# A change to a kernel

A Trainium2 kernel in raw Bass. Each change is traced through the code before it is run; then its result is given, and at the end why.

## The inputs

From the reference program:

~~~python
D_MODEL = 2048
BATCH = 1
SEQ = 256
DEPTH = 2
MIX_WIDTH = D_MODEL
A_HEAD_DIM = 64
A_WIDTH = 3 * D_MODEL // 8
A_Q_HEADS = A_WIDTH // A_HEAD_DIM
A_KV_HEADS = A_Q_HEADS // 3
A_GROUP = A_Q_HEADS // A_KV_HEADS
A_KV_WIDTH = A_KV_HEADS * A_HEAD_DIM
WINDOW = 128
ATTN_BLOCK = 128
ROPE_THETA = 500000.0
ROT_DIM = A_HEAD_DIM // 4
B_WIDTH = D_MODEL // 4
B_CONV_WIDTH = 31
C_HEAD_DIM = 128
C_HEADS = (MIX_WIDTH - A_WIDTH - B_WIDTH) // C_HEAD_DIM
C_WIDTH = C_HEADS * C_HEAD_DIM
C_CONV_WIDTH = 4
CHUNK = 64
EPS = 1e-6
MAX_POS_OFFSET = 4096
COL_SPLITS = (A_WIDTH, A_KV_WIDTH, A_KV_WIDTH, A_WIDTH,
              2 * B_WIDTH, B_WIDTH,
              3 * C_WIDTH, C_HEADS, C_HEADS, C_WIDTH)
IN_COLS = sum(COL_SPLITS)
EXPAND = 2
D_INNER = EXPAND * D_MODEL
PLE_DIM = 256
N_MIXERS = 2
POOL_WINDOWS = (2, 4, 8, 16)
N_POOL_GROUPS = len(POOL_WINDOWS)
POOL_GROUP_DIM = D_INNER // N_POOL_GROUPS
LRU_HEADS = 16
LRU_BLOCK = D_INNER // LRU_HEADS
CONV_WIDTH = 4
def setup_inputs(seed=0):
    out = dict(first_inputs(seed))
    for name, value in second_inputs(seed + 1).items():
        if name != "x":
            out[name + "_2"] = value
    return out
def setup_inputs(seed=0):
    import zlib
    import numpy as np
    out = dict(_drawn_inputs(seed))
    spreads = {}
    factors = {'norm_w': 2.894,
     'q_norm_w': 8.0,
     'k_norm_w': 8.0,
     'sinks': 18.051,
     'b_conv_b': 5.075,
     'b_ln_w': 8.0,
     'b_ln_b': 8.0,
     'b_pw_b': 6.482,
     'c_onorm_w': 5.056,
     'conv_b_2': 26.952,
     'lru_ba_2': 194.001,
     'lru_bx_2': 64.0,
     'g_ple_in_2': 32.84,
     'g_pre_2': 6.934,
     'g_post_2': 8.0,
     'pool_b_2': 8.0,
     'pool_scale_2': 8.0,
     'lru_wa_2': 4.732,
     'g_ple_out_2': 8.0}
    for name, (base, spread) in spreads.items():
        noise = np.random.default_rng([zlib.crc32(name.encode()), seed]).standard_normal(out[name].shape)
        drawn = base * np.exp(spread * noise) if base else spread * noise
        out[name] = __import__('jax').numpy.asarray(drawn.astype(out[name].dtype))
    for name, factor in factors.items():
        out[name] = (out[name] * factor).astype(out[name].dtype)
    return out
~~~

## The kernel

This version passes the check below. Parts that the changes do not touch are left out, as marked.

~~~python
import numpy as np
import concourse.bass as bass
from concourse import mybir
from contextlib import ExitStack
F32 = mybir.dt.float32
F32R = mybir.dt.float32r
I32 = mybir.dt.int32
ALU = mybir.AluOpType
ACT = mybir.ActivationFunctionType
AX = mybir.AxisListType
T = 256
NRAW = 5
NSPL = 4
SPLIT = ("w_in", "w_vba", "w_out", "w_in_2", "w_out_2", "w_ple_gate_2", "w_ple_2", "pool_w_2", "lru_w")
SLOT = 2048
WARM = 8
# ... lines 17 to 23 stand in the diff
def piece(i):
    return range(sum(PIECES[:i]), sum(PIECES[:i + 1]))
def plan():
    ch = []
    def cols(name, l, c0, n, nkt=16, step=4):
        for k in range(0, nkt, step):
            ch.append((name, l, k, min(step, nkt - k), c0, n))
    for i in range(NP):
        ch.append(("w_in", 0, piece(i)[0], PIECES[i], 2048, 512))
    for l in range(2):
# ... lines 34 to 49 left out
        for part, gs in ((early, (0, 1)), (soon, (0, 1)), (early + soon, (2,)), (soon + late, (3,))):
            for g in gs:
                for k, n in part:
                    ch.append(("w_out", l, k, n, 512 * g, 512))
# ... lines 54 to 57 left out
    def o(l, g):
        for i in range(4):
            for k in (0, 4):
                ch.append(("w_out_2", l, 8 * g + k, 4, 512 * i, 512))
    def pool(g):
        for i in range(2):
            for k in (0, 4):
# ... lines 65 to 73 stand in the diff
    for g in range(4):
        z(0, g, 0), z(0, g, 1)
        if g > 0:
            o(0, g - 1)
        pool(g)
        if g < 3:
            u(0, g + 1, 0), u(0, g + 1, 1)
    for k in (0, 4):
# ... lines 82 to 87 stand in the diff
            z(1, n // 2, n % 2)
            u(1, (n + 1) // 2, (n + 1) % 2)
        if n in (2, 4):
            o(1, n // 2 - 1)
# ... lines 92 to 95 left out
    for k in (0, 4):
        for i in range(4):
            ch.append(("w_out_2", 1, 24 + k, 4, 512 * i, 512))
    post(1)
    return ch
# ... lines 101 to 107 left out
    up = lambda m: ((i[:, None] // m) == (i[None, :] // m)) & ((i[:, None] % m) < m // 2) & ((i[None, :] % m) >= m // 2)
# ... lines 109 to 135 left out
def column_table():
    at, n = {}, 0
    const = const_columns()
    for name in table_order():
        at[name] = n
        n += const[name].shape[1] if name in const else int(np.prod(SHAPE[name])) // (128 if name in CHAN else 1)
    return at, n
class Signals:
    def __init__(self, nc, ctx):
        self.sem = {n: ctx.enter_context(nc.semaphore("s_" + n)) for n in SEMS}
        self.count = {}
        self.at = {}
        self.bank = {}
        self.final = False
    def up(self, name, *key, by=1):
        self.count[name] = self.count.get(name, 0) + by
        if not self.final:
            assert not key or (name, key) not in self.at, (name, key)
            self.at[name, key] = self.count[name]
        return self.sem[name], by
    def to(self, name, *key):
        return self.sem[name], self.at[name, key] if self.final else 1
    def has(self, name, *key):
        return (name, key) in self.at
# ... lines 160 to 168 left out
    def wait_ge(self, sem, value):
        if self.seen.get(id(sem), 0) < value:
            self.seen[id(sem)] = value
            self.e.wait_ge(sem, value)
def rest(n):
    for _ in range(n):
        yield
def sides_of():
# ... lines 177 to 180 left out
    def pump():
        for g in list(active):
            move(g)
    def finish(g):
        while g in active:
            move(g)
    def begin(g, first=False):
# ... lines 188 to 194 stand in the diff
    split_at = [c for c in range(NCH) if chunks[c][0] in SPLIT]
    split_no = {c: s for s, c in enumerate(split_at)}
    ctx = ExitStack()
    with ctx:
# ... lines 199 to 205 left out
        WH = ctx.enter_context(nc.sbuf_tensor("WH", [128, NSPL, SLOT], F32R))
# ... lines 207 to 219 left out
        O = over("O", 0, [128, 2, 2048])
# ... lines 221 to 225 left out
        E = over("E", 14336, [128, 2, 2048])
        PS = ctx.enter_context(nc.psum_tensor("PS", [128, 4096], F32))
        K = Signals(nc, ctx)
        up, to = K.up, K.to
# ... lines 230 to 238 left out
            return Q[:, 4096 + off:4096 + off + n]
        def quad(ap):
            return ap.rearrange("p (u c) -> p u c", u=4)
        def pair(ap):
# ... lines 243 to 249 stand in the diff
                return PS[:, 2048 * (g % 2) + 512 * b:2048 * (g % 2) + 512 * b + 512]
            if g in LAST_G:
                return PS[:, 1024 * (g % 4) + 512 * b:1024 * (g % 4) + 512 * b + 512]
            return PS[:, 1024 * (g % 2) + 512 * b:1024 * (g % 2) + 512 * b + 512]
        def sums(g, b, k):
            v = PS[:, 2048 * (g % 2) + 1024 * b:2048 * (g % 2) + 1024 * b + 1024]
            return v.rearrange("p (i k t) -> p i k t", i=2, k=2)[:, :, k, :]
        def sbank(*key):
            i = K.bank.get(key, 0)
            return PS[:, 2048 + 512 * i:2560 + 512 * i]
# ... lines 260 to 276 left out
        CFT = sc(16950, 1024)
# ... lines 278 to 285 left out
        PTL = over("PTL", 21760, [128, 2, 256], F32R)
        PTH = nc.alloc_sbuf_tensor_at("PTH", [128, 2, 256], F32R, offset=q_at - 4 * 512)
        ZT = Q[:, 8192:10240].rearrange("p (i c) -> p i c", i=8)
        PU, PA, PB = (Q[:, 18432 + 1088 * k:19520 + 1088 * k].rearrange("p (i c) -> p i c", i=4) for k in range(3))
# ... lines 290 to 305 left out
        def hl_of(n, kt):
            return ("norm_v", n, "hl", kt | 1 if n in (1, 2) and kt < 12 else kt)
# ... lines 308 to 313 left out
        count = {}
        for c, ch in enumerate(chunks):
            count[ch[0], ch[1]] = c
        za_end = {}
        for c, (name, l, k0, nk, c0, n) in enumerate(chunks):
            if name == "w_in" and c0 == 1792:
                za_end[l] = c
        out_end = [count["w_out", l] for l in range(2)]
# ... lines 322 to 328 stand in the diff
            if name == "w_out" and c0 == 1536:
                free_h[l + 1, k0] = c
        H_END = {1: out_end[0], 2: out_end[1], 3: pool_end, 4: gate_end[0], 5: lru_end}
        def load_x(e, i):
            ks = piece(i)
            e.dma_start(X0[:, ks.start:ks.stop, :], xT_d[:, 256 * ks.start:256 * ks.stop].rearrange(
                "p (k t) -> p k t", t=256)).then_inc(*up(f"xt{i}", by=16))
        def sync(e, w):
            K_slot = [0]
            off = 0
            for c, (name, l, k0, nk, c0, n) in enumerate(chunks):
                if c == NP + 4:
                    e.dma_start(TB[:, NM:], tab[:, NM:]).then_inc(*up("tab", by=16))
                if c == NP:
                    e.dma_start(TB[:, NH:NM], tab[:, NH:NM]).then_inc(*up("near", by=16))
                    e.dma_start(POSI[:, 0:2], pos_d).then_inc(*up("pos", by=16))
                if c >= NRAW:
                    w.wait_ge(*to("chunk", c - NRAW))
                m = nk * n
                e.dma_start(W[:, c % NRAW, 0:m], wall[off:off + 128 * m].rearrange("(p f) -> p f", p=128)).then_inc(
                    *up(f"w{c % NRAW}", c, by=16))
                off += 128 * m
                if c == 0:
                    e.dma_start(TB[:, 0:NH], tab[:, 0:NH]).then_inc(*up("head", by=16))
# ... lines 353 to 355 left out
            for g in range(4):
                w.wait_ge(*to("x_v", "end", 1, g))
                e.dma_start(ov[:, :, 512 * g:512 * g + 512], X[:, :, 512 * g:512 * g + 512]).then_inc(
                    *up("out", g, by=16))
            w.wait_ge(*to("out", 3))
        def tensor(e, w):
            begin, pump, finish = sides_of()
# ... lines 363 to 366 left out
            def side(key, *free):
# ... lines 368 to 372 left out
                K.bank[key] = i
                return PS[:, 2048 + 512 * i:2560 + 512 * i]
            def released(g):
                before = (g - 3, g - 2) if g in (POOL_G[1], LRU_G[1]) else (g - 2,)
                if g in range(LAST_G.start, LAST_G.stop + 2):
                    before = ((LRU_G[-2], LRU_G[-2], LRU_G[-1], LRU_G[-1]) + tuple(LAST_G))[g - LAST_G.start:][:1]
                for ev in ("ev_a", "ev_v"):
                    for k in before:
                        if K.has(ev, k):
                            w.wait_ge(*to(ev, k))
                if g in (POOL_G[0], LRU_G[0]):
# ... lines 384 to 386 left out
            class Group:
                def __init__(self, src, ready, ncols, mode, nk):
# ... lines 389 to 391 left out
                    self.bank = [bank(self.g, b) for b in range(ncols // 128 if mode == "wide" else 2)]
                def feed(self, kts=None, col=0, half=None, hi_first=False):
# ... lines 394 to 396 left out
                    name, l, k0, nk, c0, n = chunks[c]
# ... lines 398 to 407 left out
                    kts = range(k0, k0 + nk) if kts is None else kts
                    for kl, kt in enumerate(kts):
# ... lines 410 to 417 left out
                        if hi_first:
                            passes = ((hi, x[0]), (lo, x[0]), (hi, x[1]))
                            w.wait_ge(*to("norm_a", 0, "hh", kt))
                        for n_p, (wt, s) in enumerate(passes):
# ... lines 422 to 436 left out
                            if end and half is None:
                                i.then_inc(*up("chunk", c))
                            elif end:
                                i.then_inc(*up("half", *half))
# ... lines 441 to 445 left out
                def wide(self):
                    c = here["c"]
                    name, l, k0, nk, c0, n = chunks[c]
# ... lines 449 to 452 left out
                    for n_p, (part, wt) in enumerate(order):
# ... lines 454 to 456 left out
                        for kl in range(nk):
# ... lines 458 to 465 left out
                            if n_p == 1 and kl == nk - 1:
                                i.then_inc(*up("chunk", c))
# ... lines 468 to 471 left out
                def halves(self, l):
                    c = here["c"]
                    name, _, k0, nk, c0, n = chunks[c]
# ... lines 475 to 477 left out
                    for j in range(2):
# ... lines 479 to 483 left out
                        i.then_inc(*(up("chunk", c) if j else up("half", "t0", l)))
# ... lines 485 to 527 left out
            def factors():
                w.wait_ge(*to("near"))
# ... lines 530 to 561 left out
            def delta_net(l):
# ... lines 563 to 588 left out
                def blocks(k):
                    for u in range(6 * k, 6 * k + 6):
                        for r, rows in enumerate((lo, hi)):
                            at = slice(64 * (u % 6), 64 * (u % 6) + 64)
                            near, wide = slice(64 * u, 64 * u + 64), slice(128 * u + 64 * r, 128 * u + 64 * r + 64)
# ... lines 594 to 812 left out
            def block1(l):
# ... lines 814 to 852 left out
                gc.feed()
                turn(n, 0, "ev_v", g16)
                gc.feed()
# ... lines 856 to 858 left out
                for k in SOON:
                    gd.feed()
                    if k == 0:
                        turn(n, 2, "ev_v", g16 + 2)
            def out_part(l, g, halves=1):
                if l == 0:
                    def ready(kt):
                        return [("y_v", "pool", g, (kt - 8 * g) // 4)]
                else:
                    def ready(kt):
                        n = 2 * g + (kt - 8 * g) // 4
                        return [("y_v", "lru", n, (kt % 4) // 2 if n == 7 else 0)]
                for hf in range(halves):
                    for i in range(4):
                        Group(lambda kt: YS[:, kt - 8 * g], ready, 512, "tm",
                              8 // halves).all()
            def pool_layer():
                assert here["g"] + 1 == POOL_G[0]
# ... lines 877 to 883 left out
                for g in range(4):
# ... lines 885 to 888 left out
                    for i in range(2):
                        Group(lambda kt: D[:, kt], lambda kt: [("d_v", g, kt // 4)], 512, "wide",
# ... lines 891 to 894 left out
            def lru_layer():
                def gates(n):
                    c = here["c"]
                    hi, lo = (v[:, i, :].rearrange("p (k n) -> p k n", k=8)
                              for v, i in ((WH, split_no[c] % NSPL), (WL, c % NRAW)))
# ... lines 900 to 904 left out
                    for k0 in (0, 4):
                        for kl in range(2):
                            for h in range(2):
                                uh, ul = UH[:, 2 * h + kl, :], UL[h][:, kl, :]
                                for n_p, (wt, s) in enumerate(((lo, uh), (hi, ul), (hi, uh))):
                                    for j in range(2):
                                        i = mm(bank(g, k0 // 2 + h)[:, 256 * j:256 * j + 256],
                                               wt[:, k0 + 2 * h + kl, 128 * j:128 * j + 128], s,
                                               start=(kl == 0 and n_p == 0 and j == 0), stop=(kl == 1 and n_p == 2))
                        if k0 == 0:
                            i.then_inc(*up("half", "gate", n))
                        else:
                            i.then_inc(*up("chunk", c))
# ... lines 918 to 923 stand in the diff
                opening(4, *((i, "x_v", "end", 0, i) for i in (2, 3)))
                for n in range(8):
                    if n < 7:
                        proj(4, 512, "wide")
                        proj(4, 512, "wide")
                    if n in (2, 4):
                        out_part(1, n // 2 - 1)
                    gates(n)
                    if n == 6:
# ... lines 933 to 942 stand in the diff
                for i in range(2):
                    proj(n, 512, "tm")
                g = Group(from_h, lambda kt: [hl_of(n, kt)], 512, "tm", 16)
                for _ in range(3):
                    g.feed()
                g.halves(l)
            w.wait_ge(*to("warm"))
            for i in range(WARM):
                mm(PS[:, 3968:4096], RBT[:, 0:128], RBT[:, 128:256])
# ... lines 952 to 957 left out
        def scalar(e, w):
            begin, pump, finish = sides_of()
            here = {"c": 0, "g": 0}
            past = []
            def act(o, a, f, *sig, lag=0, **k):
                if len(past) > lag:
                    w.wait_ge(*past[-1 - lag])
                sig = sig or ("step_a",)
                e.activation(o, a, f, **k).then_inc(*up(*sig))
                past.append((K.sem[sig[0]], K.count[sig[0]]))
            def lnexp():
                e.preload_act_table_set(LNEXP)
            def high(c):
# ... lines 971 to 974 left out
                if s >= NSPL:
                    w.wait_ge(*to("chunk", split_at[s - NSPL]))
                e.activation(WH[:, s % NSPL, 0:m], W[:, c % NRAW, 0:m], ACT.Copy).then_inc(*up("hi", c))
            def tick(again=False):
                if not again:
                    high(here["c"] + NSPL - 1)
                    here["c"] += 1
                for _ in range(4):
                    pump()
            def group(n):
                for _ in range(n):
                    tick()
                here["g"] += 1
                w.wait_ge(*to("chunk", here["c"] - 1))
# ... lines 989 to 1002 left out
            def first_sums(dst, g, *ready):
                for r in ready:
                    w.wait_ge(*to(*r))
                for b in range(2):
                    act(dst(b), sums(g, b, 0), ACT.Copy, *(("ev_a", g) if b else ()), lag=b)
            def skip(n):
                for _ in range(n):
                    tick()
# ... lines 1011 to 1019 left out
            def upper(n, i):
                if n:
                    w.wait_ge(*to("chunk", H_END[n]))
                for k in (4 * i, 4 * i + 2):
                    turned(n, k, HH, "hh")
            def entry(n):
                def upper_of(k, after):
                    w.wait_ge(*to("chunk", free_h[n, after]))
# ... lines 1028 to 1057 left out
            def taps(l, i, n, g):
                yield
                if l:
                    w.wait_ge(*to("saved", l))
# ... lines 1062 to 1175 left out
            def attention(l):
# ... lines 1177 to 1186 left out
                for k in range(5):
                    dst = QT[:, 512 * k:512 * k + 512] if k < 3 else KT2[:, 512 * (k - 3):512 * (k - 3) + 512]
# ... lines 1189 to 1223 left out
                e.dma_start(X[:, :, :], xs_d if l else xv_d).then_inc(*up("back", l, by=16))
                yield
            xs_d, xv_d = (v.rearrange("(t p) c -> p t c", t=2) for v in (xsave, xin))
            def block1(l):
                if l:
# ... lines 1229 to 1233 left out
                    e.dma_start(xs_d, X[:, :, :]).then_inc(*up("saved", l, by=16))
                else:
                    for i in range(NP):
# ... lines 1237 to 1241 left out
                        if i == 0:
                            w.wait_ge(*to("head"))
# ... lines 1244 to 1253 left out
                if l:
                    tick()
# ... lines 1256 to 1264 left out
                for t in range(2):
                    act(AV[:, 256 * t:256 * t + 256], bank(g, t)[:, 0:256], ACT.Copy, *(("ev_a", g) if t else ()),
# ... lines 1267 to 1278 left out
                for i in range(2):
                    g = group(4)
                    for t in range(2):
                        act(qv[:, t, 512 * i:512 * i + 512], bank(g, t), ACT.Copy, *(("ev_a", g) if t else ()),
# ... lines 1283 to 1287 left out
                for k in (10, 12):
                    w.wait_ge(*to("dn_v", l, "y"))
                    act(YC[:, k - 10:k - 8, 0, :], Y[:, k:k + 2, :], ACT.Copy, "y_a", l, k, lag=k // 2 - 5)
                skip(1)
                group(2)
                def ysplit(k, lag, *ready):
                    w.wait_ge(*to(*ready))
                    act(HH[:, k:k + 2, :], Y[:, k:k + 2, :], ACT.Copy, "y_a", l, k, lag=lag)
# ... lines 1296 to 1298 left out
                for _ in range(6):
                    tick()
# ... lines 1301 to 1303 left out
                for _ in range(4):
                    tick()
# ... lines 1306 to 1310 left out
            def out_part(l, g, halves=1):
                for hf in range(halves):
                    for i in range(4):
                        if g == 3 and hf == halves - 1:
                            if i == 0:
                                finish(here["last"])
                                w.wait_ge(*(to("y_v", "lru", 7, 1) if l else to("y_v", "pool", 3, 1)))
# ... lines 1318 to 1323 stand in the diff
                        if g == 3 and hf == halves - 1:
                            sumsq(3 + 4 * l, i, JUNK, O, ("ev_v", gi))
            def load_pt(l):
                e.dma_start(Q[:, 21760:22272], pT_d[:, 512 * l:512 * l + 512]).then_inc(*up("pT", l, by=16))
            def upper_pt(l):
                w.wait_ge(*to("pT", l))
                act(PTH[:, :, :], PT, ACT.Copy, "u_a", "pT", l)
            def load_gain(l, i):
                cs = slice(512 * i, 512 * i + 512)
                e.dma_start(GP[:, cs], gpost_d[l:l + 1, cs].to_broadcast([128, 512])).then_inc(
                    *up(f"gpost{i}", l, by=16))
            def load_last_gain(l):
                e.dma_start(GL, gplo_d[l:l + 1, :].to_broadcast([128, 2048])).then_inc(*up("gple", l, by=16))
            def pool_layer():
                def windows(g, i):
                    for _ in range(3):
                        yield
                    w.wait_ge(*to("d_v", "src", g, i))
                    if g:
                        w.wait_ge(*to("chunk", mix_end[g - 1]))
                    src = (PA, PB)[g % 2]
                    act(DH[:, 4 * i:4 * i + 4, :], src[:, :, 16:272], ACT.Copy, "u_a", "d", g, i)
                    yield
                def load_u(g):
                    for i in range(2):
                        if (g, i) == (0, 0):
                            tick()
# ... lines 1351 to 1353 left out
                            tick()
                            load_pt(0)
                            tick()
                            skip(1)
                        else:
                            gi = group(4)
                            finish(here["win"])
                            first_sums(lambda b: PU[:, 2 * b:2 * b + 2, 16:272], gi,
                                       ("d_v", g, 0) if i else ("d_v", g - 1, 1))
# ... lines 1363 to 1365 left out
                for g in range(4):
                    if g == 1:
                        upper_pt(0)
                    for i in range(2):
                        gi = group(4)
                        first_sums(lambda b: ZT[:, 4 * i + 2 * b:4 * i + 2 * b + 2, :], gi,
                                   *([("y_v", "pool", g - 1, 1)] if g else []))
# ... lines 1373 to 1377 left out
                    for i in range(2):
# ... lines 1379 to 1382 left out
                        if g:
                            w.wait_ge(*to("chunk", oend))
                        act(YH[:, 4 * i:4 * i + 4, :], ZT[:, 4 * i:4 * i + 4, :], ACT.Copy, "y_a", "pool", g, i)
# ... lines 1386 to 1390 left out
            def lru_layer():
                def evict_gates(n, gi):
                    if n > 1:
                        w.wait_ge(*to("y_v", "lru", n - 2, 0))
                    for k, (dst, bias) in enumerate(((LRU[n % 2][0], "lru_ba_2"), (LRU[n % 2][1], "lru_bx_2"))):
                        if k:
                            w.wait_ge(*to("chunk", gate_chunk[n]))
                        else:
                            w.wait_ge(*to("half", "gate", n))
                        for j in range(4):
                            act(dst[:, 256 * j:256 * j + 256],
                                bank(gi, 2 * k + j // 2)[:, 256 * (j % 2):256 * (j % 2) + 256], ACT.Sigmoid,
                                *((("ev_a", gi) if k else ("u_a", "r", n)) if j == 3 else ()),
                                bias=tb(bias, 4 * n + j), scale=1.0, lag=min(4 * k + j, 3))
                def chain(n):
# ... lines 1406 to 1424 left out
                    for k in range(parts):
                        j0 = 4 * (n % 2) + m * k
                        w.wait_ge(*to("z_v", n, k))
                        if n > 1 and k == 0 and n // 2 > 0:
# ... lines 1429 to 1434 stand in the diff
                upper(4, 2)
                for i in range(2):
                    sumsq(6, i, JUNK, X, ("x_v", "end", 0, i))
                tick()
# ... lines 1439 to 1448 left out
                def first_tap(n, gi):
                    yield from rest(6)
                    w.wait_ge(*to("ev_v", gi))
                    if n > 1:
                        w.wait_ge(*to("chunk", gate_chunk[n - 2]))
# ... lines 1454 to 1461 left out
                    if n:
                        w.wait_ge(*to("chunk", gate_chunk[n - 1]))
                    act(UH[:, :, :], ucs[n % 2], ACT.Copy, "u_a", "uh", n)
# ... lines 1465 to 1473 left out
                ch = None
                def load_z(n):
                    gi = group(4)
                    first_sums(lambda b: ZT[:, 4 * (n % 2) + 2 * b:4 * (n % 2) + 2 * b + 2, :], gi,
# ... lines 1478 to 1485 stand in the diff
                        if ch:
                            finish(ch)
                    if n in (2, 4):
                        out_part(1, n // 2 - 1)
                        o_end[n // 2 - 1] = here["c"] - 1
                    tick()
# ... lines 1492 to 1494 left out
                    if n == 7:
                        finish(ch)
                    ch = begin(chain(n))
                    if n == 6:
                        out_part(1, 2)
                        o_end[2] = here["c"] - 1
# ... lines 1501 to 1521 stand in the diff
                        load_last_gain(l)
                if l == 0:
                    load_pt(1)
                upper(n, 3)
                for k in range(2):
                    tick()
# ... lines 1528 to 1530 left out
                def sigmoid(i, t, gi):
                    cs = slice(512 * i, 512 * i + 512)
                    act(O[:, t, cs], bank(gi, t), ACT.Sigmoid, *(("ev_a", gi) if t else ("post_a", "sg", l, i)),
                        scale=SM[:, 10 + t:11 + t], bias=0.0)
                def square(i, t):
                    w.wait_ge(*to("post_v", "m", l, i, t))
                    act(JUNK, E[:, t, 512 * i:512 * i + 512], ACT.Square, "norm_a", "ss", 5 + 4 * l, i, t,
                        accum_out=SM[:, 4 * t + i:4 * t + i + 1])
                for i in range(3):
                    gi = group(4 if i else 2)
                    for t in range(2):
                        sigmoid(i, t, gi)
                    if i == 0:
# ... lines 1544 to 1549 stand in the diff
                w.wait_ge(*to("chunk", here["c"] - 1))
                sigmoid(3, 1, gi)
                lnexp()
                rstd(5 + 4 * l, SM[:, 12:14])
# ... lines 1554 to 1562 left out
        def vector(e, w):
            begin, pump, finish = sides_of()
            here = {"c": 0, "g": 0}
            past = []
            def before(lag=0):
                if len(past) > lag:
                    w.wait_ge(*past[-1 - lag])
            def after(sig):
                sig = sig or ("step_v",)
                s = up(*sig)
                past.append((s[0], K.count[sig[0]]))
# ... lines 1574 to 1598 left out
            def low(c):
                if c >= NCH or c not in split_no:
                    return
                s, m = split_no[c], chunks[c][3] * chunks[c][5]
                w.wait_ge(*to("hi", c))
                e.tensor_tensor(WL[:, c % NRAW, 0:m], W[:, c % NRAW, 0:m], WH[:, s % NSPL, 0:m].bitcast(F32),
                                ALU.subtract).then_inc(*up("lo", c))
            def tick(again=False):
                if not again:
                    low(here["c"] + NSPL - 1)
                    here["c"] += 1
                for _ in range(4):
                    pump()
            def group(n):
                for _ in range(n):
                    tick()
                here["g"] += 1
                w.wait_ge(*to("chunk", here["c"] - 1))
                return here["g"] - 1
            def group_ahead(n):
                for _ in range(n - 1):
                    tick()
                w.wait_ge(*to("chunk", here["c"]))
                here["c"] += 1
                for _ in range(4):
                    pump()
# ... lines 1625 to 1633 left out
            def lower(n, i):
                for k in range(4 * i, 4 * i + 4):
                    w.wait_ge(*to("norm_a", n, "hh", k | 1))
                    stt(HL[:, k, :], sbank("norm", n, k - k % 2)[:, 256 * (k % 2):256 * (k % 2) + 256],
                        TB[:, gain[n] + k:gain[n] + k + 1], HH[:, k, :].bitcast(F32), ALU.mult, ALU.subtract,
                        "norm_v", n, "hl", k, lag=k % 4)
# ... lines 1640 to 1665 left out
            def first_opening():
                for i in range(NSPL - 1, NP):
                    tick()
# ... lines 1669 to 1671 left out
                tick()
# ... lines 1673 to 1675 left out
                for _ in range(2):
                    tick()
                here["g"] += 1
                w.wait_ge(*to("norm_a", 0, "rb"))
                w.wait_ge(*to("chunk", here["c"] - 1))
                return here["g"] - 1
            def opening(n, sid):
                tick()
                if n == 4:
                    lower(n, 2)
                    tick()
                if n:
                    lower(n, 3)
                total(sid)
                w.wait_ge(*to("norm_a", "rstd", sid))
# ... lines 1691 to 1697 stand in the diff
                tick()
                here["g"] += 1
                w.wait_ge(*to("chunk", here["c"] - 1))
                return here["g"] - 1
            def scaled(dst, g, nb=2):
                for b in range(nb):
                    tt(dst(b), pair(bank(g, b)), rb(2), ALU.mult, *(("ev_v", g) if b == nb - 1 else ()), lag=b)
            def summed(dst, g):
                w.wait_ge(*to("ev_a", g))
                for b in range(2):
                    tt(dst(b), dst(b), sums(g, b, 1), ALU.add, lag=b)
                for b in range(2):
                    tt(dst(b), dst(b), rb(2), ALU.mult, *(("ev_v", g) if b else ()), lag=1)
            def rope_tables():
                posf, ang, kk = SM[:, 12:14], SM[:, 16:32], SM[:, 32:48]
                w.wait_ge(*to("near"))
                w.wait_ge(*to("pos"))
# ... lines 1715 to 1722 left out
                for shift, add, dst in ((0.0, 0.0, ROPE[:, 0:16]), (0.25, float(np.float32(np.pi / 2)), ROPE[:, 16:32])):
# ... lines 1724 to 1728 left out
                    stt(dst, kk, -C1, ang, ALU.mult, ALU.add)
                    stt(dst, kk, -C2, dst, ALU.mult, ALU.add)
                    stt(dst, kk, -C3, dst, ALU.mult, ALU.add)
                    ts(dst, dst, add, lim, ALU.add, ALU.min)
                    ts(dst, dst, -lim, None, ALU.max, None, *(("norm_v", "rope") if shift else ()))
# ... lines 1734 to 1760 left out
            def decays(l):
                w.wait_ge(*to("dn_a", l, "th"))
                ts(bt, gs[:, 84:96], 0.5, 0.5, ALU.mult, ALU.add, "dn_v", l, "beta")
                w.wait_ge(*to("tab"))
# ... lines 1765 to 1868 left out
            def conformer(l):
# ... lines 1870 to 1884 left out
                half = CFT[:, 0:512]
# ... lines 1886 to 1989 left out
            def block1(l):
# ... lines 1991 to 2005 left out
                for t in range(2):
                    for k in range(2):
                        dst = gs[:, 120 + 12 * k:132 + 12 * k].rearrange("p (h t) -> p h t", h=6)
# ... lines 2009 to 2038 left out
                def add_x(i, g):
                    w.wait_ge(*to("back", l))
# ... lines 2041 to 2056 left out
            def lower_pt(l):
                w.wait_ge(*to("u_a", "pT", l))
                tt(PTL[:, :, :], PT, PTH[:, :, :].bitcast(F32), ALU.subtract, "d_v", "pT", l)
# ... lines 2060 to 2082 left out
            def pool_layer():
                def windows(g, i):
                    src, k = PU, 1
                    for s in range(g + 1):
                        dst = (PA, PB)[s % 2]
# ... lines 2088 to 2123 left out
                for g in range(4):
# ... lines 2125 to 2132 left out
                    for i in range(2):
                        gi = group(2)
                        finish(here["z"])
                        for j in range(4):
                            n = 4 * i + j
                            w.wait_ge(*to("ev_a", gi))
                            stt(MIX[:, j, :], bank(gi, j)[:, 256:512], tb("pool_b_2", 8 * g + n), MIX[:, j, :],
# ... lines 2140 to 2142 left out
                        tt(YL[:, 4 * i:4 * i + 4, :], ZT[:, 4 * i:4 * i + 4, :],
                           YH[:, 4 * i:4 * i + 4, :].bitcast(F32), ALU.subtract, "y_v", "pool", g, i)
# ... lines 2145 to 2148 left out
            def lru_layer():
# ... lines 2150 to 2166 left out
                def chain(n, gi):
# ... lines 2168 to 2173 left out
                    w.wait_ge(*to("ev_a", gi))
# ... lines 2175 to 2196 left out
                    for k in range(parts):
                        js = slice(j0 + m * k, j0 + m * (k + 1))
                        w.wait_ge(*to("y_a", "lru", n, k))
                        tt(YL[:, js, :], ZT[:, js, :], YH[:, js, :].bitcast(F32), ALU.subtract, "y_v", "lru", n, k)
                    yield
                def decay_rates():
                    yield from rest(23)
                    yield from softplus(c8, ng, SM[:, 960:1056], 32, "step_a", "c8")
                    ts(ng, c8, 8.0, None, ALU.mult, None)
# ... lines 2206 to 2218 stand in the diff
                        summed(lambda b: RAWL[:, 2 * b:2 * b + 2, 3:259], g)
                        cv = begin(conv(n + 1))
                        if ch:
                            finish(ch)
                    if n in (2, 4):
                        out_part(1, n // 2 - 1)
                    tick()
                    here["g"] += 1
                    if n == 7:
                        finish(ch)
                    ch = begin(chain(n, here["g"] - 1))
                    if n == 6:
                        out_part(1, 2)
                summed(lambda b: ZT[:, 4 + 2 * b:6 + 2 * b, :], group(4))
                here["last"] = ch
# ... lines 2234 to 2256 stand in the diff
                w.wait_ge(*to("gple", l))
                def gated(i, t, g):
                    v = E[:, t, 512 * i:512 * i + 512]
                    w.wait_ge(*(to("ev_a", g) if t else to("post_a", "sg", l, i)))
                    tt(v, v, O[:, t, 512 * i:512 * i + 512], ALU.mult, "post_v", "m", l, i, t, lag=t)
                def squared(i, t):
                    v = E[:, t, 512 * i:512 * i + 512]
# ... lines 2264 to 2266 left out
                def gained(i, t):
                    v = E[:, t, 512 * i:512 * i + 512]
                    if i < 3:
                        w.wait_ge(*to("norm_a", "ss", 5 + 4 * l, i, t))
# ... lines 2271 to 2280 stand in the diff
                for t in range(2):
                    gated(3, t, here["g"] - 1)
                    squared(3, t)
                total(5 + 4 * l)
                gained(3, 0)
                w.wait_ge(*to("norm_a", "rstd", 5 + 4 * l))
                for i in range(4):
# ... lines 2288 to 2290 left out
                    for t in range(2):
                        stt(X[:, t, cs], E[:, t, cs], SM[:, 12 + t:13 + t], X[:, t, cs], ALU.mult, ALU.add,
                            *(("x_v", "end", l, i) if t else ("x_v", "first", "end", l) if i == 0 else ()),
                            lag=1 if i == 3 and t else min(2 * i + t, 3))
                    if l == 0 and i in (1, 2):
                        lower(4, i - 1)
            zero(RBT[:, :], "warm")
            for i in range(NSPL - 1):
                low(i)
# ... lines 2300 to 2307 left out
        for f, _ in engines:
            f(Quiet(), Waits(Quiet()))
        K.count, K.final = {}, True
        block = ctx.enter_context(nc.Block())
        @block.sync
        def _(e):
            sync(e, Waits(e))
        @block.tensor
        def _(e):
            tensor(e, Waits(e))
        @block.vector
        def _(e):
            vector(e, Waits(e))
        @block.scalar
        def _(e):
            scalar(e, Waits(e))
def kernel(**inputs):
# ... lines 2325 to 2331 left out
    ch = plan()
    total = sum(128 * nk * n for _, _, _, nk, _, n in ch)
    wall = np.empty(total, np.float32)
    off = 0
    for name, l, k0, nk, c0, n in ch:
        a = (flat[name] if name in flat else arr[name])[l][128 * k0:128 * (k0 + nk), c0:c0 + n]
        wall[off:off + 128 * nk * n] = a.reshape(nk, 128, n).transpose(1, 0, 2).ravel()
# ... lines 2339 to 2341 left out
    for name in table_order():
        if name in const:
            cols.append(const[name])
        elif name in CHAN:
            cols.append(arr[name].reshape(-1, 128).T)
        else:
            cols.append(np.broadcast_to(arr[name].reshape(1, -1), (128, arr[name].size)))
    tab = np.ascontiguousarray(np.concatenate(cols, axis=1))
    pT = np.ascontiguousarray(arr["p_2"][:, 0].reshape(2, 256, 2, 128).transpose(3, 0, 2, 1).reshape(128, 1024))
    arrays = {
        "wall": wall, "tab": tab, "pT": pT,
        "pos": np.ascontiguousarray(arr["positions"].reshape(2, 128).T),
        "x": np.ascontiguousarray(arr["x"].reshape(256, 2048)),
        "xT": np.ascontiguousarray(arr["x"].reshape(256, 16, 128).transpose(2, 1, 0).reshape(128, 4096)),
        "g_post": np.ascontiguousarray(arr["g_post_2"]), "g_ple_out": np.ascontiguousarray(arr["g_ple_out_2"]),
    }
    nc = bacc.Bacc("TRN2", target_bir_lowering=False, num_devices=1, dynamic_dma_scratch_size=1024)
    d = {n: nc.dram_tensor("in_" + n, a.shape, mybir.dt.from_np(a.dtype), kind="ExternalInput").ap()
# ... lines 2360 to 2365 stand in the diff
~~~

## The check

Each version is built for the chip and then run in the instruction-level simulator with its race detector on. The run must end, and the outputs must be finite and agree with the reference within bounds. A version can fail by a data race, a semaphore race, a deadlock, NaN or inf, wrong values, a read of memory that it has not written, or a refusal by the build. The simulator fills memory that was never written with NaN and refuses most reads of bytes that still belong to an earlier tile. The race detector takes semaphore waits and drains, with what follows from them, as order. Queue order serves between TensorE's matmuls and transposes, except in the row-tile case below; on another engine it does not order a compute instruction's write after an earlier compute instruction's read, whatever the distance. It also counts as data races, when nothing orders them, two engines on one PSUM bank and 32-partition quadrant, reads included; two matmuls from different row tiles of one tiling mode into one bank and quadrant; and two Pool instructions in which different Q7 cores both read or both write the same 16 partitions, the cores being counted from each operand's start partition. A wait on an engine's compute instruction covers its earlier compute instructions. Most reads of SBUF or PSUM bytes last written under another tensor's name are refused, padding included.

## Change 1, to the kernel above

~~~diff
--- before.py
+++ after.py
@@ -17,7 +17,7 @@
 PIECES = (1, 1, 1, 1, 2, 2, 2, 2, 2, 2)
 NP = len(PIECES)
 LNEXP = "natural_log_exp_and_others"
-SEMS = ("warm", "head", "near", "tab", "pos", "xt0", "xt1", "xt2", "xt3", "xt4", "xt5", "xt6", "xt7", "xt8", "xt9", "w0", "w1", "w2", "w3", "w4", "saved", "back", "gpost0", "gpost1", "gpost2", "gpost3", "gple", "pT", "out",
+SEMS = ("warm", "head", "near", "tab", "pos", "xt0", "xt1", "xt2", "xt3", "xt4", "xt5", "xt6", "xt7", "xt8", "xt9", "w0", "w1", "w2", "w3", "w4", "saved", "back", "gpost0", "gpost1", "gpost2", "gpost3", "gple", "pT", "parked", "fetched", "out",
         "chunk", "half", "norm_p", "dn_p", "cf_p", "at_p",
         "hi", "ev_a", "norm_a", "dn_a", "cf_a", "at_a", "y_a", "u_a", "step_a", "post_a",
         "lo", "ev_v", "norm_v", "dn_v", "cf_v", "at_v", "y_v", "x_v", "uc_v", "d_v", "z_v", "step_v", "post_v")
@@ -65,9 +65,12 @@
                 ch.append(("pool_w_2", g, k, 4, 512 * i, 512))
     def gates(n):
         ch.append(("lru_w", 0, 8 * n, 8, 0, 256))
+    def ple(l, g):
+        ch.append(("w_ple_2", l, 0, 2, 1024 * g, 1024))
     def post(l):
-        for g in range(2):
-            ch.append(("w_ple_2", l, 0, 2, 1024 * g, 1024))
+        ple(l, 0)
+        if l == 0:
+            ple(l, 1)
         for g in range(4):
             cols("w_ple_gate_2", l, 512 * g, 512)
     u(0, 0, 0), u(0, 0, 1)
@@ -82,6 +85,7 @@
         for i in range(4):
             ch.append(("w_out_2", 0, 24 + k, 4, 512 * i, 512))
     post(0)
+    ple(1, 1)
     u(1, 0, 0)
     for n in range(8):
         if n < 7:
@@ -188,7 +192,7 @@
         active.insert(0 if first else len(active), g)
         return g
     return begin, pump, finish
-def program(nc, wall, tab, pos_d, pT_d, xin, xT_d, gpost_d, gplo_d, xsave, out):
+def program(nc, wall, tab, pos_d, pT_d, xin, xT_d, gpost_d, gplo_d, xsave, esave, out):
     chunks = plan()
     NCH = len(chunks)
     AT, NT = column_table()
@@ -243,7 +247,7 @@
             return ap.rearrange("p (a c) -> p a c", a=2)
         def three(ap):
             return ap[:, 0:384].rearrange("p (h c) -> p h c", h=3)
-        POOL_G, LRU_G = range(41, 84), range(93, 128)
+        POOL_G, LRU_G = range(41, 84), range(95, 130)
         LAST_G = range(LRU_G.stop, LRU_G.stop + 8)
         def bank(g, b):
             if g in POOL_G or g in LRU_G:
@@ -322,7 +326,6 @@
         lru_end = max(c for c, ch in enumerate(chunks) if ch[0] == "w_in_2" and ch[1] == 1)
         pool_end = max(c for c, ch in enumerate(chunks) if ch[0] == "w_in_2" and ch[1] == 0)
         gate_end = [count["w_ple_gate_2", l] for l in range(2)]
-        ple_end = count["w_ple_2", 0]
         SOON = (0, 4, 6, 10, 14)
         free_h = {}
         for c, (name, l, k0, nk, c0, n) in enumerate(chunks):
@@ -918,6 +921,8 @@
                     here["c"] += 1
                     for _ in range(4):
                         pump()
+                for i in (2, 3):
+                    p_group(1, i)
                 assert here["g"] + 1 == LRU_G[0]
                 for i in range(2):
                     turn(4, i, "x_v", "end", 0, i)
@@ -933,10 +938,13 @@
                         out_part(1, 2)
                 proj(4, 512, "wide")
                 out_part(1, 3, halves=2)
+            def p_group(l, i):
+                g = Group(lambda kt: (PTH[:, kt], PTL[:, kt]), lambda kt: [("d_v", "pT", l)], 512, "tm", 2)
+                g.feed(kts=range(2), col=512 * (i % 2), half=None if i % 2 else (l, i))
             def post(l, n):
                 for i in range(4):
-                    g = Group(lambda kt: (PTH[:, kt], PTL[:, kt]), lambda kt: [("d_v", "pT", l)], 512, "tm", 2)
-                    g.feed(kts=range(2), col=512 * (i % 2), half=None if i == 1 or i == 3 else (l, i))
+                    if i < 2 or l == 0:
+                        p_group(l, i)
                     if i:
                         turn(n, i - 1, "x_v", "mid", l, i - 1)
                 opening(n, (3, "x_v", "mid", l, 3), mode="tm")
@@ -1318,6 +1326,8 @@
                             load_gain(l, i)
                         gi = group(2 // halves)
                         if g == 0:
+                            if l:
+                                w.wait_ge(*to("parked", 3))
                             for t in range(2):
                                 act(O[:, t, 512 * i:512 * i + 512], bank(gi, t), ACT.Copy,
                                     *(("ev_a", gi) if t else ()), lag=t)
@@ -1429,6 +1439,10 @@
                             w.wait_ge(*to("chunk", o_end[n // 2 - 1]))
                         act(YH[:, j0:j0 + m, :], ZT[:, j0:j0 + m, :], ACT.Copy, "y_a", "lru", n, k)
                     yield
+                w.wait_ge(*to("post_v", "m", 0, 1, 1))
+                for i in (2, 3):
+                    p_out(1, i, O, 512 * (i - 2))
+                    park(i)
                 upper(4, 0)
                 upper(4, 1)
                 tick()
@@ -1478,8 +1492,6 @@
                                *([("y_v", "lru", n - 2, 0)] if n > 1 else []))
                     return begin(gate(ZT[:, 4 * (n % 2):4 * (n % 2) + 4, :], gi, "u_a", "lz", n))
                 for n in range(8):
-                    if n == 1:
-                        upper_pt(1)
                     if n < 7:
                         load_z(n)
                         load_u(n + 1)
@@ -1501,21 +1513,31 @@
                 load_z(7)
                 here["last"] = ch
                 out_part(1, 3, halves=2)
+            def p_out(l, i, dst, c0):
+                tick(again=i in (0, 2))
+                gi = here["g"]
+                here["g"] += 1
+                if i in (0, 2):
+                    w.wait_ge(*to("half", l, i))
+                else:
+                    w.wait_ge(*to("chunk", here["c"] - 1))
+                if i == 0:
+                    w.wait_ge(*(to("y_v", "pool", 3, 1) if l == 0 else to("y_v", "lru", 7, 1)))
+                for t in range(2):
+                    act(dst[:, t, c0:c0 + 512], bank(gi, t), ACT.Copy, *(("ev_a", gi) if t else ()), lag=t)
+            ev = esave.rearrange("(t p) c -> p t c", t=2)
+            def park(i):
+                w.wait_ge(*past[-1])
+                e.dma_start(ev[:, :, 512 * (i - 2):512 * (i - 1)], O[:, :, 512 * (i - 2):512 * (i - 1)]).then_inc(
+                    *up("parked", i, by=16))
             def post(l, n):
                 rstd(3 + 4 * l, SM[:, 12:14])
                 for i in range(4):
-                    tick(again=i in (0, 2))
-                    gi = here["g"]
-                    here["g"] += 1
-                    if i in (0, 2):
-                        w.wait_ge(*to("half", l, i))
-                    else:
-                        w.wait_ge(*to("chunk", here["c"] - 1))
-                    if i == 0:
-                        w.wait_ge(*(to("y_v", "pool", 3, 1) if l == 0 else to("y_v", "lru", 7, 1)))
-                    for t in range(2):
-                        act(E[:, t, 512 * i:512 * i + 512], bank(gi, t), ACT.Copy, *(("ev_a", gi) if t else ()),
-                            lag=t)
+                    if i < 2 or l == 0:
+                        p_out(l, i, E, 512 * i)
+                    if l and i == 0:
+                        w.wait_ge(*to("parked", 3))
+                        e.dma_start(E[:, :, 1024:2048], ev).then_inc(*up("fetched", by=16))
                     if i:
                         upper(n, i - 1)
                     else:
@@ -1544,6 +1566,8 @@
                         w.wait_ge(*to("norm_v", "sum", 4 + 4 * l))
                     for t in range(2):
                         square(i, t)
+                    if l == 0 and i == 1:
+                        upper_pt(1)
                 gi = skip(4)
                 w.wait_ge(*to("half", "t0", l))
                 sigmoid(3, 0, gi)
@@ -1691,7 +1715,7 @@
                 for t in range(2):
                     ts(DIAG[:, t, :], ident, SM[:, 10 + t:11 + t], None, ALU.mult, None,
                        *(("norm_v", n, "diag") if t else ()), lag=t)
-                for _ in range(1 if n == 4 else 2):
+                for _ in range(2):
                     tick()
                 w.wait_ge(*to("norm_p", n, "rb"))
                 copy(RBT[:, :], sbank("norm", n, "rb")[:, 0:256], "norm_v", n, "rb")
@@ -2206,13 +2230,12 @@
                     ts(c8, c8, -8.0, None, ALU.mult, None, "step_v", "c8")
                 ts(ng, TB[:, AT["lru_L_2"]:AT["lru_L_2"] + 32], -1.0, None, ALU.mult, None, "step_v", "ng")
                 zero(RAWL[:, :, 0:3])
+                here["g"] += 2
                 scaled(lambda b: RAWL[:, 2 * b:2 * b + 2, 3:259], opening(4, 6))
                 cv = begin(conv(0))
                 begin(decay_rates())
                 ch = None
                 for n in range(8):
-                    if n == 1:
-                        lower_pt(1)
                     if n < 7:
                         summed(lambda b: ZT[:, 4 * (n % 2) + 2 * b:4 * (n % 2) + 2 * b + 2, :], group(4))
                         g = group(4)
@@ -2234,23 +2257,35 @@
                 out_part(1, 3, halves=2)
             def post(l, n):
                 w.wait_ge(*to("norm_a", "rstd", 3 + 4 * l))
-                for i in range(4):
+                def add_o(i):
                     cs = slice(512 * i, 512 * i + 512)
                     for t in range(2):
                         stt(X[:, t, cs], O[:, t, cs], SM[:, 12 + t:13 + t], X[:, t, cs], ALU.mult, ALU.add,
                             *(("x_v", "mid", l, i) if t else ("x_v", "first", "mid", l) if i == 0 else ()),
                             lag=min(2 * i + t, 3))
-                for _ in range(4):
-                    pump()
-                for i in range(3):
-                    lower(n, i)
+                if l == 0:
+                    for i in range(4):
+                        add_o(i)
+                    for i in range(3):
+                        lower(n, i)
+                        low(here["c"] + NSPL - 2)
+                        if i < 2:
+                            here["c"] += 1
+                    here["g"] += 4
+                    lower(n, 3)
+                else:
+                    add_o(0)
+                    add_o(1)
+                    lower(n, 0)
+                    add_o(2)
+                    lower(n, 1)
                     low(here["c"] + NSPL - 2)
-                    if i < 2:
-                        here["c"] += 1
-                    for _ in range(4):
-                        pump()
-                here["g"] += 4
-                lower(n, 3)
+                    here["c"] += 1
+                    add_o(3)
+                    lower(n, 2)
+                    low(here["c"] + NSPL - 2)
+                    here["g"] += 2
+                    lower(n, 3)
                 for _ in range(2):
                     tick()
                 total(4 + 4 * l)
@@ -2271,10 +2306,14 @@
                     tt(v, v, GL[:, 512 * i:512 * i + 512], ALU.mult, lag=t)
                 for i in range(3):
                     g = group(4 if i else 2)
+                    if l and i == 2:
+                        w.wait_ge(*to("fetched"))
                     for t in range(2):
                         gated(i, t, g)
                     for t in range(2):
                         gained(i, t)
+                    if l == 0 and i == 1:
+                        lower_pt(1)
                 for _ in range(4):
                     tick()
                 here["g"] += 1
@@ -2360,6 +2399,7 @@
          for n, a in arrays.items()}
     out = nc.dram_tensor("out_0", (256, 2048), F32, kind="ExternalOutput").ap()
     xsave = nc.dram_tensor("xsave", (256, 2048), F32, kind="Internal").ap()
-    program(nc, d["wall"], d["tab"], d["pos"], d["pT"], d["x"], d["xT"], d["g_post"], d["g_ple_out"], xsave, out)
+    esave = nc.dram_tensor("esave", (256, 1024), F32, kind="Internal").ap()
+    program(nc, d["wall"], d["tab"], d["pos"], d["pT"], d["x"], d["xT"], d["g_post"], d["g_ple_out"], xsave, esave, out)
     r = run(nc, [{"in_" + n: a for n, a in arrays.items()}], core_ids=[0])
     return r.results[0]["out_0"].reshape(1, 256, 2048)
~~~

### Trace

1. Hunks, in order.
- SEMS gains "parked" and "fetched".
- `plan`: layer 1's second `w_ple_2` chunk moves to just after `post(0)`, before `u(1,0,0)`.
- `program` takes DRAM `esave`.
- `LRU_G` moves from `range(93, 128)` to `range(95, 130)`; `LAST_G`, derived from it, moves from 128..135 to 130..137. This touches PSUM banks.
- `ple_end` is removed.
- tensor: `p_group(1, 2)` and `p_group(1, 3)` run before the LRU layer; `post(1)` keeps only i = 0, 1.
- scalar: `p_out` into O, `park` to DRAM, a fetch into E, a "parked" wait in `out_part` at g == 0, and `upper_pt(1)` moved into `post(0)`.
- vector: group and chunk counters change, `post` is reordered, `lower_pt(1)` moves, and a "fetched" wait is added.
- `kernel`: `esave` is (256, 1024).

2. Chunk counts. Does each engine step over the moved chunk once? The tensor side uses half (1,2), then chunk. Scalar `p_out(1, 2)` uses `tick(again=True)`, leaving c alone except for pumping, and `p_out(1, 3)` uses a full tick. Vector opening for n == 4 now ticks twice where it ticked once. In layer 1's `post`, vector advances c once plus an extra `low(here["c"] + NSPL - 2)`, against twice in layer 0; that matches one `w_ple_2` chunk instead of two. The counts agree.

3. Group counts. `POOL_G` ends at 83. `post(0)` has four p groups and four gate groups, 84..91. The two new groups are 92 and 93, and the opening's is 94, so `assert here["g"] + 1 == LRU_G[0]` sees 94 + 1 = 95. Vector adds `here["g"] += 2`, and scalar advances twice in `p_out`. In layer 1 vector adds 2 instead of 4. The assertion holds.

4. Banks at entry. Groups 92 and 93 fall to the last line of `bank`: 1024*(g%2), that is banks 0-1 and 2-3. Group 92 waits for ev_a of 90, 93 for 91, and opening 94 (banks 0-1) for 92. Group 95 takes offset 2048 (banks 4-7), as the old 93 did. Group 96 takes banks 0-3 and waits `(g - 3, g - 2)` = 93, 94, which are exactly the two users of those banks. The shift by 2 keeps parity here, so entry is sound.

5. Banks at the exit. `LRU_G` holds 7*2 projections less the opening's share, plus u/z bookkeeping: z and u for n = 0..6 give 14, gates 8, `out_part` for 0, 1, 2 gives 12, and the final `proj` 1, so 35. These are 95..129, and group 129 is the final z(7). It is "wide", with four banks at 2048*(129%2) = 2048, so banks 4-7. Group 128 is at offset 0, banks 0-3.

`LAST_G` uses a modulus of 4: `PS[:, 1024 * (g % 4) + 512 * b ...]`. Before, 128%4 = 0, so the last eight groups went through banks 0-1, 2-3, 4-5, 6-7. Now 130%4 = 2: 130 takes banks 4-5, 131 banks 6-7, 132 banks 0-1, 133 banks 2-3.

What does `released` wait for? `((LRU_G[-2], LRU_G[-2], LRU_G[-1], LRU_G[-1]) + tuple(LAST_G))[g - LAST_G.start:][:1]`. For g = 130 that is `LRU_G[-2]` = 128, the user of banks 0-3. Group 130 writes banks 4-5, held by group 129. Group 131 likewise waits only for 128 while writing banks 6-7 of group 129. The list fitted the old start, divisible by 4, and does not fit the new one.

6. Does anything else order group 130 behind the eviction of 129? Its data wait is for kt 24..27: n = 6, so `("y_v", "lru", 6, 0)`. Scalar and vector both `finish(ch)` chain 6 at n == 7, before `load_z(7)` on scalar and `summed(..., group(4))` on vector. So that signal comes before group 129's sums are read. Its split-weight waits are "hi"/"lo" of that chunk; `high(here["c"] + NSPL - 1)` runs three chunks ahead, so it comes while the chunks of 129 are being ticked, before `first_sums`. The extra lines at 384-386 belong to `g in (POOL_G[0], LRU_G[0])` and do not reach 130. On TensorE, 130 simply follows 129.

Meanwhile scalar waits for 129's last chunk and then reads `sums(g, b, 0)` in banks 4-7, and vector later reads `sums(g, b, 1)`. Nothing orders the matmuls of 130 and 131 after these reads. The PSUM page of the Trainium skill makes TensorE writing beside a ScalarE or VectorE read in one bank and quadrant a collision, and the bytes themselves are overwritten too.

7. After that, groups 138 and 139 (the first two of `post(1)`) take banks 0-1 and 2-3 by parity. They wait for list entries 8 and 9, `LAST_G[4]` and `[5]` = 134 and 135, which are banks 4-7. The previous users of banks 0-3 are 136 and 137. That is a second instance of the same mismatch. Inside `LAST_G`, 134..137 wait for 130..133, which have the same residue, and are sound. 132 and 133 wait for 129 though their banks 0-3 belong to 128, whose release 130 had already waited for.

8. New O writes. `p_out(1, 2)` overwrites O columns 0..511 after `w.wait_ge(*to("post_v", "m", 0, 1, 1))`, which covers the gated reads of i = 0 and 1. Columns 512..1023 are covered by the same wait. `park` waits for `past[-1]`, the last act, whose engine completion covers both t. The later rewrite of O in `out_part(1, 0)` waits "parked", 3. Two parks share one semaphore, but the wait is for the full total of 32, so partial fills cannot satisfy it. These accesses close.

9. Fetch. E[:, :, 1024:2048] is loaded after "parked" 3, following `p_out(1, 0, E, 0)`, whose wait for `("y_v", "lru", 7, 1)` is past the LRU layer's Q use. Vector waits "fetched" at i == 2 before `gated`. Scalar's squares of E follow `post_v m`. Closed.

10. PTH/PTL. `upper_pt(1)` and `lower_pt(1)` now run in `post(0)` at i == 1, after gate group chunks that TensorE issued after the layer 0 p groups, so those reads are done. `p_group` waits `("d_v", "pT", 1)`, which `lower_pt(1)` raises before it needs anything from groups 92 or 93. No cycle is formed. Whether LRU buffers overlay O before the park DMA completes depends on omitted lines.

11. Weighing. The mismatch of step 5 needs no rare timing: on every schedule group 130's release names the wrong group, and TensorE has what it needs before the eviction of 129. Wrong values would follow too, but the unordered accesses come first. The forecast is a data race on PSUM banks 4-7 between the matmuls of groups 130/131 and the reads of group 129.

Verdict before the run: it fails with a data race (chance of passing: 4 in 100).

### Result

The version failed with a data race.

~~~text
PsumBankConflict: PSUM bank conflict (core 0): Activation READ(PS) and the earlier PE WRITE(PS) both use PSUM bank 4, partitions 0-31, and nothing orders them: the earlier instruction is PE instruction #13710 and engine Activation is only synchronized with PE instructions through #13691.
Prior Instruction I-15633 :  PE Matmult out=[dt.float32@PS_set+2048:[[4096, 128], [1, 512]]] in=[dt.float32r@WL_49_set+7680:[[10240, 128], [1, 512]], dt.float32r@YS_55_set+1536:[[4096, 128], [1, 128]]] start_tensor_calc=False stop_tensor_calc=False tile_size=(128, 128) tile_position=(0, 0) 
Current Instruction I-22937 : ACT Activation wait:S[s_step_a]>=314 out=[dt.float32@Q_set+9216:[[22304, 128], [1, 512]]] in=[dt.float32@PS_set+2048:[[4096, 128], [512, 2], [1, 256]], 0, 1, 0] func=ActivationFunctionType.Copy  update:S[s_step_a]++1
~~~

## Trying a fix

Step 5 found this fault. The message's `PS_set+2048`, bank 4, is written by TensorE instruction #13710 of group 130 (`YS` operand) while Activation, ordered only through #13691, reads group 129 from those banks for `Q_set+9216`. The residue in `bank` must be counted from `LAST_G.start`.

~~~diff
--- before.py
+++ after.py
@@ -254,5 +254,6 @@
                 return PS[:, 2048 * (g % 2) + 512 * b:2048 * (g % 2) + 512 * b + 512]
             if g in LAST_G:
-                return PS[:, 1024 * (g % 4) + 512 * b:1024 * (g % 4) + 512 * b + 512]
+                at = 1024 * ((g - LAST_G.start) % 4) + 512 * b
+                return PS[:, at:at + 512]
             return PS[:, 1024 * (g % 2) + 512 * b:1024 * (g % 2) + 512 * b + 512]
         def sums(g, b, k):
~~~

Groups 130 and 131 take banks 0-3 and wait for 128; 132 and 133 take banks 4-7 and wait for 129. Groups 134 to 137 reuse the banks of 130 to 133, and 138 and 139 wait for 134 and 135, the users of their own banks 0-3, which cures step 7 too. No count or space changes. The remaining risk is a second fault in the parked O data, the fetch into E or left-out overlays; the printed waits there look complete. Chance of passing: 80 in 100.

The patched version passed the check.

The run confirms the re-based banks together with the rest of the change; the patched version was not run on a chip. The patch cures the fault and adds no wait: each last group again takes banks whose user its release names, groups 138 and 139 included. Nothing of the change is given up. In the cause, "must be counted from `LAST_G.start`" is too strong: naming the right groups in the list of `released` would also do.

## Why change 1 failed

The deciding rule is that two engines may not touch one PSUM bank and 32-partition quadrant unordered; it stands in the check and in the PSUM page of the Trainium skill. Before the change 128 % 4 = 0, so the first two last groups used banks 0-3 and their wait for 126 matched.

On a chip (not run) the failing version would be harmed: that page reports collisions and wrong reads, and group 129's sums could be overwritten before being read.

The trace in hindsight. The forecast was right. Step 5 decided it, by setting the bank of group 130 against the group that `released` names, and step 6 rightly found no other order, though it leans on left-out feed lines for the data waits of group 130. One phrase in step 5 is false: "7*2 projections less the opening's share". Nothing is deducted: 14 + 8 + 12 + 1 = 35, the total the trace used. The second mismatch, in step 7, is real in the failing code, and the patched version lacks it. Its pass also settles for the simulator the doubt in step 10 about buffers overlaying O.

To carry over. When added groups shift a global group counter, recompute every bank formula that takes it modulo a number, and check that the release wait, or another wait before the new write, covers the reads of each bank's previous user, especially where a modulus of 2 changes to 4.
